# A change to a kernel

A Trainium2 kernel in raw Bass. Each change is traced through the code before it is run; then its result is given, and at the end why.

## The inputs

From the reference program:

~~~python
D_MODEL = 1024
BATCH = 1
SEQ = 1024
DEPTH = 1
DEC_BATCH = 8
DEC_SEQ = 4
PAST_LEN = 2048
PAGE_SIZE = 128
HEAD_DIM = 64
N_ATT_HEADS = 8
ATT_DIM = N_ATT_HEADS * HEAD_DIM
CONV_DIM = D_MODEL - ATT_DIM
CONV_WIDTH = 3
MIX_IN = 3 * ATT_DIM + 3 * CONV_DIM
SPLITS = (ATT_DIM, 2 * ATT_DIM, 3 * ATT_DIM, 3 * ATT_DIM + CONV_DIM, 3 * ATT_DIM + 2 * CONV_DIM)
DILATED_PATTERNS = ((128, 1), (512, 4), (2048, 16))
ATT_WINDOW_MAX = 2048
Q_BLOCK = 128
N_BUCKETS = 32
MAX_DISTANCE = 2048
N_GROUPS = 4
EXPERTS_PER_GROUP = 8
N_EXPERTS = N_GROUPS * EXPERTS_PER_GROUP
TOP_K = 2
D_EXPERT = 256
D_PLE = 256
EPS = 1e-6
NEG = -1e30
kernel_name = "hybrid_dilated_attn_shortconv_hmoe_step"
_drawn_inputs = setup_inputs
def setup_inputs(seed: int = 0) -> dict:
    key = jax.random.key(seed)
    ks = jax.random.split(key, 26)
    f32 = jnp.float32
    w_buf = min(ATT_WINDOW_MAX, PAST_LEN)
    def nrm(k, shape, scale):
        return scale * jax.random.normal(k, shape, f32)
    def gain(k, shape):
        return 1.0 + 0.1 * jax.random.normal(k, shape, f32)
    return {
        "x_prompt": nrm(ks[0], (BATCH, SEQ, D_MODEL), 1.0),
        "x_sample": nrm(ks[1], (DEC_BATCH, DEC_SEQ, D_MODEL), 1.0),
        "cache_k": nrm(ks[2], (DEPTH, DEC_BATCH, w_buf, N_ATT_HEADS, HEAD_DIM), 1.0),
        "cache_v": nrm(ks[3], (DEPTH, DEC_BATCH, w_buf, N_ATT_HEADS, HEAD_DIM), 1.0),
        "state_conv": nrm(ks[4], (DEPTH, DEC_BATCH, CONV_WIDTH - 1, CONV_DIM), 1.0),
        "p_prompt": nrm(ks[5], (DEPTH, BATCH, SEQ, D_PLE), 1.0),
        "p_sample": nrm(ks[6], (DEPTH, DEC_BATCH, DEC_SEQ, D_PLE), 1.0),
        "rel_bias": nrm(ks[7], (N_BUCKETS, N_ATT_HEADS), 0.5),
        "g_mix": gain(ks[8], (DEPTH, D_MODEL)),
        "w_in": nrm(ks[9], (DEPTH, D_MODEL, MIX_IN), D_MODEL ** -0.5),
        "q_gain": gain(ks[10], (DEPTH, HEAD_DIM)),
        "k_gain": gain(ks[11], (DEPTH, HEAD_DIM)),
        "conv_w": nrm(ks[12], (DEPTH, CONV_WIDTH, CONV_DIM), CONV_WIDTH ** -0.5),
        "g_out_att": gain(ks[13], (DEPTH, ATT_DIM)),
        "g_out_conv": gain(ks[14], (DEPTH, CONV_DIM)),
        "w_out": nrm(ks[15], (DEPTH, D_MODEL, D_MODEL), D_MODEL ** -0.5),
        "g_ffn": gain(ks[16], (DEPTH, D_MODEL)),
        "w_router_group": nrm(ks[17], (DEPTH, D_MODEL, N_GROUPS), D_MODEL ** -0.5),
        "w_router_expert": nrm(ks[18], (DEPTH, D_MODEL, N_EXPERTS), D_MODEL ** -0.5),
        "w_gate": nrm(ks[19], (DEPTH, N_EXPERTS, D_MODEL, D_EXPERT), D_MODEL ** -0.5),
        "w_up": nrm(ks[20], (DEPTH, N_EXPERTS, D_MODEL, D_EXPERT), D_MODEL ** -0.5),
        "w_down": nrm(ks[21], (DEPTH, N_EXPERTS, D_EXPERT, D_MODEL), D_EXPERT ** -0.5),
        "g_ple": gain(ks[22], (DEPTH, D_MODEL)),
        "w_ple_gate": nrm(ks[23], (DEPTH, D_MODEL, D_MODEL), D_MODEL ** -0.5),
        "w_ple_proj": nrm(ks[24], (DEPTH, D_PLE, D_MODEL), D_PLE ** -0.5),
    }
def setup_inputs(seed=0):
    import zlib
    import numpy as np
    out = dict(_drawn_inputs(seed))
    spreads = {}
    factors = {'g_ple': 4.103}
    for name, (base, spread) in spreads.items():
        noise = np.random.default_rng([zlib.crc32(name.encode()), seed]).standard_normal(out[name].shape)
        drawn = base * np.exp(spread * noise) if base else spread * noise
        out[name] = __import__('jax').numpy.asarray(drawn.astype(out[name].dtype))
    for name, factor in factors.items():
        out[name] = (out[name] * factor).astype(out[name].dtype)
    return out
~~~

## The kernel

This version passes the check below. Parts that the changes do not touch are left out, as marked.

~~~python
import math
from contextlib import ExitStack
import numpy as np
import concourse.bass as bass
from concourse import mybir
F32 = mybir.dt.float32
I32 = mybir.dt.int32
BF16 = mybir.dt.bfloat16
ALU = mybir.AluOpType
ACT = mybir.ActivationFunctionType
AX = mybir.AxisListType
P = 128
D = 1024
# ... lines 14 to 16 left out
PT = SEQ // P
TILES = PT + 1
# ... lines 19 to 24 left out
DC = D // P
# ... lines 26 to 29 left out
GROUPS, EPG = 4, 8
NE = GROUPS * EPG
FE = 256
PLE = 256
# ... lines 34 to 39 left out
NOV = 16
NBLK = NE + NOV
NTH = -(-TOK // CAP)
ZLEN = 1152
RG = GROUPS + NE
# ... lines 45 to 52 left out
def constants():
# ... lines 54 to 83 left out
    misc[:, 0:NE] = np.arange(NE)
    misc[:, NE:NE + NTH - 1] = CAP * np.arange(1, NTH)
    misc[:SAMP, 63] = 1.0
    c["c_misc"] = misc
    tok = (P * np.arange(TILES)[None, :] + r[:, None])
    code = np.stack([np.stack([tok, kk * TOK + tok], -1) for kk in range(2)], 2)
    c["c_code"] = code.astype(np.int32).reshape(P, TILES * 4)
    c["c_blk"] = np.tile(np.arange(NOV, dtype=np.float32)[None, :], (P, 1))
    return c
class Tile:
    def __init__(self, t, u, k, rows=P):
        self.t, self.u, self.k, self.rows = t, u, k, rows
        self.first = isinstance(t, int) and t == 0
        self.early = isinstance(t, int) and t < 2
T = TILES
USES = ((TILES + 1) // 2, TILES // 2)
# ... lines 100 to 102 left out
def fixed(t):
    return Tile(t, t % 2, t // 2, P if t < PT else SAMP)
def over_tiles(eng, step):
    step(None, fixed(0), fixed(1))
# ... lines 107 to 109 left out
    step(fixed(6), fixed(7), fixed(8))
    step(fixed(7), fixed(8), None)
def waits_end(eng, seen):
    eng.sem_inc(seen, 1)
def rows_of(prompt, sample, a):
    return sample if a.rows == SAMP else prompt[bass.ds(a.t * P, P), :]
# ... lines 116 to 119 left out
def _build(nc, I, O, ctx):
    sem_cache = {}
    def S(name):
        if name not in sem_cache:
            sem_cache[name] = ctx.enter_context(nc.semaphore(name))
        return sem_cache[name]
# ... lines 126 to 130 left out
    list_dram = nc.dram_tensor("list_dram", [CAP * NBLK, 2], I32).ap()
# ... lines 132 to 145 left out
    gmix = sb("gmix", DC)
# ... lines 147 to 159 left out
    xT = view(R1, 0, DC, TOK)
    wA = view(R1, 8448, DC, 3 * AD)
    wB = [R1[:, 20736 + 3072 * s:20736 + 3072 * (s + 1)].rearrange("p (a b c) -> p a b c", a=DC, b=3) for s in range(2)]
    QT = view(R2, 0, NG, SEQ)
    KT = view(R2, 4096, NG, SEQ)
    V = view(R2, 8192, TILES, H, DH + 1)
# ... lines 166 to 176 left out
    xTs = [view(R4, 1024 * s, DC, P) for s in range(2)]
# ... lines 178 to 190 left out
    att = view(R1, 22016, TILES, AD)
# ... lines 192 to 205 left out
    w_rt = view(R1, 10240, DC, RG)
    x_re = [view(R1, 10528 + 1024 * s, D) for s in range(2)]
    m_st = [view(R1, 12576 + 1024 * s, D) for s in range(2)]
    mT = [view(R1, 14624 + 1024 * s, DC, P) for s in range(2)]
# ... lines 210 to 213 left out
    h = view(R1, 0, TILES, D)
# ... lines 215 to 220 left out
    r_ms, r_h1, r_h2, r_t, r_tot, r_rank, r_a = (scratch(T, NE) for _ in range(7))
    r_cum = scratch(T + 1, NE)
    r_big = scratch(NE, NTH - 1)
    r_ov = scratch(4, NE)
    r_bb = scratch(NOV, NE)
# ... lines 226 to 229 left out
    pos_i = sb("pos_i", 2 * TILES, I32)
    code = sb("code", 4 * TILES, I32)
# ... lines 232 to 234 left out
    lg = sb("lg", TILES * RG)[:, :].rearrange("p (t c) -> p t c", t=TILES)
    SLOTS = [R4[:, 0:6144], R2[:, 0:6144], R1[:, 9216:15360], R1[:, 15360:21504]]
    wg = [s[:, 0:2048].rearrange("p (c f) -> p c f", c=DC) for s in SLOTS]
    wu = [s[:, 2048:4096].rearrange("p (c f) -> p c f", c=DC) for s in SLOTS]
    wd = [s[:, 4096:6144].rearrange("p (c f) -> p c f", c=2) for s in SLOTS]
    xg = [R3[0:CAP, 1024 * s:1024 * (s + 1)] for s in range(2)]
    xgT = [view(R3, 2048 + DC * CAP * s, DC, CAP) for s in range(2)]
# ... lines 242 to 244 left out
    lists = sb("lists", 2 * NBLK, I32)
# ... lines 246 to 248 left out
    hnT = [view(R1, 17408 + 1024 * s, DC, P) for s in range(2)]
    gs = [view(R1, 19456 + 1024 * s, D) for s in range(2)]
    ot = [view(R2, 1024 * s, D) for s in range(2)]
    w_pp = view(R2, 2048, 2, D)
    p_in = [view(R2, 4096 + 256 * s, PLE) for s in range(2)]
    pT = [view(R2, 4608 + 256 * s, 2, P) for s in range(2)]
    junkH = R2[:, 5120:5120 + 512].bitcast(BF16)
    w12 = sb("w12", 2 * TILES)[:, :].rearrange("p (k t) -> p k t", k=2)
# ... lines 257 to 265 left out
    bank = [ctx.enter_context(nc.psum_tensor(f"pair{i}", [P, 1024], F32)) for i in range(4)]
    bk = [bank[i // 2][:, 512 * (i % 2):512 * (i % 2) + 512] for i in range(8)]
    w_in_r = I["w_in"][0].rearrange("(p c) n -> p c n", c=DC)
    w_conv_r = I["w_in"][0].rearrange("(p c) (s q m) -> p c s q m", c=DC, s=6, m=P)
    wg_r = I["w_gate"][0].rearrange("e (p c) f -> e p (c f)", c=DC)
    wu_r = I["w_up"][0].rearrange("e (p c) f -> e p (c f)", c=DC)
# ... lines 272 to 278 left out
    def _(sp):
# ... lines 280 to 282 left out
        const(gmix[:, :], I["g_mix"][0].rearrange("(p c) -> p c", c=DC))
        def load_x(a):
            if not a.early:
                sp.wait_ge(S("xT_full"), 2 * a.t - 2)
            sp.dma_start(x_in[a.u][0:a.rows, :], rows_of(xp, xs, a)).then_inc(S(f"in{a.u}"), 16)
        load_x(fixed(0))
# ... lines 289 to 308 left out
        load_x(fixed(1))
# ... lines 310 to 312 left out
        over_tiles(sp, lambda prev, cur, nxt: load_x(nxt) if prev is not None and nxt is not None else None)
# ... lines 314 to 318 left out
        sp.wait_ge(S("prj_full"), 3 * TILES)
# ... lines 320 to 351 left out
            sp.dma_start(w_out[:, c, :], I["w_out"][0].rearrange("(c p) n -> p c n", p=P)[:, c, :]).then_inc(S("wout_in"), 16)
        sp.wait_ge(S("sample_done"), 2)
        sp.wait_ge(S("v_out"), 16 * TILES)
        sp.dma_start(gffn, I["g_ffn"][0:1, :].broadcast_to([P, D])).then_inc(S("wout_in"), 16)
        sp.dma_start(w_rt[:, :, 0:GROUPS], I["w_router_group"][0].rearrange("(p c) n -> p c n", c=DC)).then_inc(S("wout_in"), 16)
        sp.dma_start(w_rt[:, :, GROUPS:RG], I["w_router_expert"][0].rearrange("(p c) n -> p c n", c=DC)).then_inc(S("wout_in"), 16)
        sp.dma_start(gple, I["g_ple"][0:1, :].broadcast_to([P, D])).then_inc(S("gple_in"), 16)
        def load_x2(a):
            if not a.early:
                sp.wait_ge(S("h_done"), 2 * a.t - 2)
            sp.dma_start(x_re[a.u][0:a.rows, :], rows_of(xp, xs, a)).then_inc(S(f"in{a.u}"), 16)
        def load_expert(e, s):
            sp.dma_start(SLOTS[s][:, 0:2048], wg_r[e]).then_inc(S(f"w_in{s}"), 16)
            sp.dma_start(SLOTS[s][:, 2048:4096], wu_r[e]).then_inc(S(f"w_in{s}"), 16)
            sp.dma_start(SLOTS[s][:, 4096:6144], wd_r[e]).then_inc(S(f"w_in{s}"), 16)
        load_x2(fixed(0))
        load_expert(0, 0)
        over_tiles(sp, lambda prev, cur, nxt: load_x2(nxt) if nxt is not None else None)
        sp.wait_ge(S("logits_done"), TILES)
        sp.wait_ge(S("out0"), 32 * USES[0])
        sp.wait_ge(S("out1"), 32 * USES[1])
        for s in range(1, 4):
            load_expert(s, s)
        with sp.Fori(0, NE // 4 - 1) as i:
            for s in range(4):
                sp.wait_ge(S("y_full"), 8 * i + 2 * s + 2)
                load_expert(4 * i + 4 + s, s)
        sp.wait_ge(S("routed"), 1)
        for c in range(DC):
            sp.dma_start(w_pg[c], I["w_ple_gate"][0].rearrange("(p c) n -> p c n", c=DC)[:, c, :]).then_inc(S("wpg_in"), 16)
        sp.wait_ge(S("y_full"), 2 * NE)
        over = sp.value_load(small_i[0:1, 0:1], min_val=0, max_val=NOV)
        with sp.If(over > 0):
            for s in range(4):
                load_expert(sp.value_load(ov_e[0:1, s:s + 1], min_val=0, max_val=NE - 1), s)
            with sp.Fori(1, NOV // 4) as i:
                for s in range(4):
                    sp.wait_ge(S("y_full"), 2 * NE + 8 * i + 2 * s - 6)
                    load_expert(sp.value_load(ov_e[0:1, bass.ds(4 * i + s, 1)], min_val=0, max_val=NE - 1), s)
# ... lines 391 to 400 stand in the diff
                sp.wait_ge(S("pT_full"), a.t - 1)
            lo = y_dram[SEQ:TOK, :] if a.rows == SAMP else y_dram[bass.ds(a.t * P, P), :]
# ... lines 403 to 410 stand in the diff
    def _(pool):
        pool.memset(relbd, 0.0).then_inc(S("relbd_zero"), 1)
        pool.memset(eps, EPS).then_inc(S("ones_set"), 1)
        pool.memset(V[:, :, :, DH:DH + 1], 1.0).then_inc(S("ones_set"), 1)
        pool.memset(ones[:, :], 1.0).then_inc(S("ones_set"), 1)
        pool.memset(lists[0:CAP, :], 4 * TOK).then_inc(S("lists_set"), 1)
        pool.wait_ge(S("lists_set"), 1)
        pool.dma_start(list_dram.rearrange("(s b) c -> s (b c)", b=NBLK), lists[0:CAP, :]).then_inc(S("list_blank"), 16)
        pool.wait_ge(S("bias_done"), 3)
        pool.dma_start(brev, bp).then_inc(S("brev_out"), 16)
        def xt_copy(a):
            pool.wait_ge(S("xT_done"), 2 * a.t + 2)
            pool.tensor_copy(xT[:, :, bass.ds(a.t * P, a.rows)], xTs[a.u][:, :, 0:a.rows]).then_inc(S("xT_kept"), 1)
        def store_kv(a):
            kd = rows_of(O[2], O[5], a)
            vd = rows_of(O[3], O[6], a)
            pool.wait_ge(S("qk_norm"), a.t + 1)
            pool.dma_start(kd, qk[a.u][0:a.rows, AD:2 * AD]).then_inc(S(f"out{a.u}"), 16)
            pool.wait_ge(S("prj_free"), 3 * a.t + 3)
            pool.dma_start(vd.rearrange("r (h d) -> r h d", h=H), V[0:a.rows, a.t, :, 0:DH]).then_inc(S("v_out"), 16)
        def step(prev, cur, nxt):
            if nxt is not None:
                xt_copy(nxt)
            store_kv(cur)
        xt_copy(fixed(0))
        over_tiles(pool, step)
        pool.wait_ge(S("prj_full"), 3 * TILES)
        pool.wait_ge(S("qkT_full"), 2 * TILES)
        pool.wait_ge(S("out0"), 16 * USES[0])
        pool.wait_ge(S("out1"), 16 * USES[1])
        pool.wait_ge(S("xT_kept"), TILES)
        pool.memset(u_p[:, 0:2], 0.0).then_inc(S("pad_zero"), 1)
        pool.wait_ge(S("new_done"), 1)
        pool.dma_start(O[4], new_out[0:2, :]).then_inc(S("new_out"), 16)
        pool.dma_start(O[7], new_out[2:18, :]).then_inc(S("new_out"), 16)
        def copies(a):
            if not a.early:
                pool.wait_ge(S("oC_full"), 2 * a.t - 2)
                pool.wait_ge(S("ss"), a.t + T - 1)
# ... lines 450 to 457 left out
        def step_e(prev, cur, nxt):
            if nxt is not None:
                copies(nxt)
            store_m(cur)
        copies(fixed(0))
# ... lines 463 to 467 left out
        for k in range(2):
            pool.wait_ge(S("pos_done"), k + 1)
            for t in range(TILES):
                n = P if t < PT else SAMP
                pool.indirect_dma_start(out=list_dram, out_offset=bass.IndirectOffsetOnAxis(ap=pos_i[0:n, TILES * k + t:TILES * k + t + 1], axis=0),
                                        in_=code[0:n, 4 * t + 2 * k:4 * t + 2 * k + 2], in_offset=None,
                                        bounds_check=CAP * NBLK - 1, oob_is_err=False).then_inc(S("list_out"), 16)
        pool.wait_ge(S("list_out"), 16 * 2 * TILES)
        pool.dma_start(lists[0:CAP, :], list_dram.rearrange("(s b) c -> s (b c)", b=NBLK)).then_inc(S("lists_in"), 16)
        pool.wait_ge(S("lists_in"), 16)
        pool.wait_ge(S("out0"), 32 * USES[0])
        pool.wait_ge(S("out1"), 32 * USES[1])
# ... lines 480 to 489 left out
        def scatter(n, u, k):
# ... lines 491 to 494 left out
            pool.wait_ge(S("rows_done"), 2 * n + 2)
# ... lines 496 to 499 left out
        def exchange(first, count):
            for n in range(4):
                gather(first + n, n % 2)
            for u in range(2):
                gather(first + 4 + u, u)
                scatter(first + u, u, first // 2)
            with pool.Fori(first // 2 + 1, (first + count) // 2 - 2) as i:
# ... lines 507 to 509 left out
            for n in range(4):
                scatter(first + count - 4 + n, n % 2, (first + count - 4 + n) // 2)
            for u in range(2):
                pool.wait_ge(S(f"rows_out{u}"), 16 * (first + count) // 2)
        exchange(0, NE)
        over = pool.value_load(small_i[0:1, 0:1], min_val=0, max_val=NOV)
        with pool.If(over > 0):
            exchange(NE, NOV)
        pool.end_ifs()
        def store(a):
            pool.wait_ge(S("out_done"), a.t + 1)
            pool.dma_start(rows_of(O[0], O[1], a), ot[a.u][0:a.rows, :]).then_inc(S(f"out{a.u}"), 16)
        over_tiles(pool, lambda prev, cur, nxt: store(cur))
        pool.wait_ge(S("out0"), 48 * USES[0])
        pool.wait_ge(S("out1"), 48 * USES[1])
        pool.wait_ge(S("v_out"), 16 * TILES)
        pool.wait_ge(S("new_out"), 32)
    @block.scalar
    def _(act):
# ... lines 529 to 531 left out
        def square_x(a):
            act.wait_ge(S(f"in{a.u}"), 16 * (a.k + 1))
            if not a.first:
# ... lines 535 to 543 left out
        def evac_qkv(a):
# ... lines 545 to 549 left out
            act.activation(qk[a.u][0:n, 0:AD], bk[4][0:n, :], ACT.Copy).then_inc(S("prj_free"), 1)
            act.wait_ge(S("prj_full"), 3 * a.t + 2)
            act.activation(qk[a.u][0:n, AD:2 * AD], bk[5][0:n, :], ACT.Copy).then_inc(S("prj_free"), 1)
            act.wait_ge(S("prj_full"), 3 * a.t + 3)
            act.activation(V[0:n, a.t, :, 0:DH], bk[6][0:n, :].rearrange("p (h d) -> p h d", h=H), ACT.Copy).then_inc(S("prj_free"), 1)
            act.wait_ge(S("prj_free"), 3 * a.t + 2)
            if not a.first:
# ... lines 557 to 560 left out
        def evac_qkT(a):
# ... lines 562 to 570 left out
            act.activation(dk, bk[3].rearrange("p (g n) -> p g n", g=NG)[:, :, 0:n], ACT.Copy).then_inc(S("qkT_done"), 1)
        square_x(fixed(0))
        scale_x(fixed(0))
        def step(prev, cur, nxt):
            if nxt is not None:
                square_x(nxt)
                scale_x(nxt)
            evac_qkv(cur)
            if prev is not None:
                evac_qkT(prev)
        over_tiles(act, step)
        evac_qkT(fixed(8))
        for q in range(CC):
            for j, (lo, n) in enumerate(((0, 512), (512, 512), (SEQ, SAMP))):
# ... lines 585 to 587 left out
                if q == 0 and j == 0:
                    act.wait_ge(S("xT_kept"), TILES)
                    act.wait_ge(S("prj_full"), 3 * TILES)
# ... lines 591 to 637 left out
        def square_att(a):
            act.wait_ge(S("at_copied"), a.t + 1)
            if not a.first:
# ... lines 641 to 654 left out
                act.wait_ge(S("xT_full"), 2 * (a.t + T) + j + 1)
                act.activation(mT[a.u][:, 4 * j:4 * j + 4, 0:n],
                               bk[5 + j].rearrange("p (g n) -> p g n", g=4)[:, :, 0:n], ACT.Copy).then_inc(S("mT_done"), 1)
        def step_e(prev, cur, nxt):
            if nxt is not None:
                square_att(nxt)
            if prev is not None:
                evac_mT(prev)
            square_h(cur)
        square_att(fixed(0))
        over_tiles(act, step_e)
        evac_mT(fixed(8))
        act.wait_ge(S("r_shift"), 2)
        act.activation(r_ge, r_ge, ACT.Exp).then_inc(S("r_exp"), 1)
        act.activation(r_e2, r_e2, ACT.Exp).then_inc(S("r_exp"), 1)
        def block_act(n, u, k):
            act.wait_ge(S("gu_full"), n + 1)
            gbank = bk[2 + u][:, 0:4 * CAP].rearrange("p (s j n) -> p s j n", s=2, j=2)
            act.activation(sg[u], gbank[:, 0], ACT.Silu).then_inc(S("silu"), 1)
            act.wait_ge(S("y_full"), 2 * n + 1)
            if not (isinstance(n, int) and n < 2):
                act.wait_ge(S(f"rows_out{u}"), 16 * k)
            act.activation(yo[u][:, 0:512], bk[4 + 2 * u][0:CAP, :], ACT.Copy).then_inc(S("rows_done"), 1)
            act.wait_ge(S("y_full"), 2 * n + 2)
            act.activation(yo[u][:, 512:1024], bk[5 + 2 * u][0:CAP, :], ACT.Copy).then_inc(S("rows_done"), 1)
        block_act(0, 0, 0)
        block_act(1, 1, 0)
        with act.Fori(1, NE // 2) as i:
            for u in range(2):
                block_act(2 * i + u, u, i)
        over = act.value_load(small_i[0:1, 0:1], min_val=0, max_val=NOV)
        with act.If(over > 0):
            with act.Fori(NE // 2, NBLK // 2) as i:
                for u in range(2):
                    block_act(2 * i + u, u, i)
        act.end_ifs()
        def square_f(a):
            act.wait_ge(S("h2_done"), a.t + 1)
            act.activation(junkH[0:a.rows, :], h2[a.u][0:a.rows, :], ACT.Square,
# ... lines 694 to 704 stand in the diff
                               bk[j].rearrange("p (g n) -> p g n", g=4)[:, :, 0:n], ACT.Copy).then_inc(S("mT_done"), 1)
        def gate(a):
            n = a.rows
            for j in range(2):
                act.wait_ge(S("gate_full"), 2 * a.t + j + 1)
                if j == 0 and not a.early:
                    act.wait_ge(S("out_done"), a.t - 1)
                act.activation(gs[a.u][0:n, 512 * j:512 * j + 512], bk[2 + j][0:n, :], ACT.Sigmoid).then_inc(S("gate_done"), 1)
        def step_h(prev, cur, nxt):
            if nxt is not None:
# ... lines 715 to 721 stand in the diff
    @block.vector
    def _(dve):
        dve.wait_ge(S("const_in"), 16 * NCONST)
        for j in range(3):
            dve.wait_ge(S("bias_full"), j + 1)
            c = slice(384 * j, 384 * j + 384)
            dve.tensor_tensor(bp[:, c], bk[4 + j][0:H, 0:384], logp[:, c], ALU.add).then_inc(S("bias_done"), 1)
        dve.wait_ge(S("bias_full"), 4)
        dve.tensor_tensor(bias_s[:, 0:512], bk[2], bias_s[:, 0:512], ALU.add).then_inc(S("bias_done"), 1)
        dve.wait_ge(S("bias_full"), 5)
        dve.tensor_tensor(bias_s[:, 512:SK], bk[3][:, 0:SK - 512], bias_s[:, 512:SK], ALU.add).then_inc(S("bias_done"), 1)
        dve.tensor_tensor(bias_new[:, :], bk[3][:, SK - 512:SK - 512 + 2 * SAMP], bias_new[:, :], ALU.add).then_inc(S("bias_done"), 1)
        dve.wait_ge(S("bias_full"), 6)
        dve.tensor_copy(stT[:, :], bk[7][:, 0:64]).then_inc(S("bias_done"), 1)
        dve.wait_ge(S("relbd_in"), 16 * 5)
        dve.tensor_scalar(gqk[:, 0:DH], gqk[:, 0:DH], DH ** -0.5, None, ALU.mult).then_inc(S("gq_done"), 1)
        def rstd(a):
            n, u = a.rows, a.u
            dve.wait_ge(S("ms"), a.t + 1)
            dve.reciprocal(rs_x[0:n, u:u + 1], ms_x[0:n, u:u + 1]).then_inc(S("rs_done"), 1)
        def evac_xT(a):
            n = a.rows
            if not a.early:
                dve.wait_ge(S("prj_full"), 3 * a.t - 3)
                dve.wait_ge(S("xT_kept"), a.t - 1)
            for j in range(2):
                dve.wait_ge(S("xT_full"), 2 * a.t + j + 1)
                ins = dve.tensor_tensor(xTs[a.u][:, 4 * j:4 * j + 4, 0:n],
                                        bk[j].rearrange("p (g n) -> p g n", g=4)[:, :, 0:n],
                                        gmix[:, 4 * j:4 * j + 4].unsqueeze(2).broadcast_to([P, 4, n]), ALU.mult)
                ins.then_inc(S("xT_done"), 1)
        def qk_norm(a):
            n, u = a.rows, a.u
            dve.wait_ge(S("qk_sq"), a.t + 1)
            dve.tensor_reduce(hd_s[0:n, :], qk_sq[0:n, :].rearrange("p (h d) -> p h d", d=DH), AX.X, ALU.add).then_inc(S("hd_sum"), 1)
            dve.wait_ge(S("mean"), a.t + 1)
            dve.reciprocal(hd_q[0:n, :], hd_r[0:n, :]).then_inc(S("rstd"), 1)
            dve.wait_ge(S("rstd"), a.t + 1)
            v = qk[u][0:n, :].rearrange("p (h d) -> p h d", d=DH)
# ... lines 761 to 765 left out
        def step(prev, cur, nxt):
            if nxt is not None:
                rstd(nxt)
                evac_xT(nxt)
            qk_norm(cur)
        dve.wait_ge(S("gq_done"), 1)
        rstd(fixed(0))
        evac_xT(fixed(0))
# ... lines 774 to 777 left out
        for q in range(CC):
            if q == 0:
                dve.wait_ge(S("qkT_full"), 2 * TILES)
                dve.wait_ge(S("out0"), 16 * USES[0])
                dve.wait_ge(S("out1"), 16 * USES[1])
                dve.wait_ge(S("xT_kept"), TILES)
# ... lines 784 to 809 left out
            if q == 0:
                dve.wait_ge(S("hd_sum"), TILES)
# ... lines 812 to 826 left out
        dve.tensor_copy(ssc[0:SAMP, PT:TILES], bk[7][0:SAMP, PT:TILES]).then_inc(S("ssc"), 1)
        dve.wait_ge(S("ssc"), 4)
        dve.reciprocal(rc, rc).then_inc(S("ssc"), 1)
        dve.wait_ge(S("qkT_done"), TILES)
# ... lines 831 to 913 left out
        def residual(a):
            n, u = a.rows, a.u
            dve.wait_ge(S(f"in{u}"), 16 * (a.k + 1 + USES[u]))
# ... lines 917 to 928 left out
        def make_m(a):
# ... lines 930 to 933 left out
            if not a.early:
                dve.wait_ge(S("xT_full"), 2 * (a.t + T) - 2)
                dve.wait_ge(S(f"out{u}"), 16 * (a.k + USES[u]))
# ... lines 937 to 942 left out
        def step_e(prev, cur, nxt):
            if nxt is not None:
                ra_of(nxt)
                evac_atT(nxt)
            residual(cur)
            make_m(cur)
            if prev is not None:
                take_logits(prev)
# ... lines 951 to 953 left out
        ra_of(fixed(0))
        evac_atT(fixed(0))
        over_tiles(dve, step_e)
        take_logits(fixed(8))
        dve.wait_ge(S("logits_done"), TILES)
# ... lines 959 to 964 left out
        G2, EE = GROUPS, NE
        iota = misc[:, 0:NE]
# ... lines 967 to 1002 left out
        th = misc[:, NE:NE + NTH - 1]
# ... lines 1004 to 1017 left out
        then(dve.tensor_scalar(ov_e[:, :], r_be, float(NE - 1), None, ALU.min))
        then(dve.tensor_copy(small_i[:, 0:1], incl[:, EE - 1:EE]))
        for k, hot in enumerate((r_h1, r_h2)):
# ... lines 1021 to 1030 left out
            then(dve.tensor_tensor(r_bs, r_bs, r_c, ALU.add))
            then(dve.tensor_scalar(r_bs, r_bs, float(NE - 1), None, ALU.add))
            then(dve.tensor_tensor(r_x, idx, r_bs, ALU.subtract))
            then(dve.tensor_tensor(r_x, r_x, r_z, ALU.mult))
            then(dve.tensor_tensor(r_bs, r_bs, r_x, ALU.add))
            then(dve.scalar_tensor_tensor(r_x, r_s, float(NBLK), r_bs, ALU.mult, ALU.add))
            then(dve.tensor_copy(pos_i[:, TILES * k:TILES * k + TILES], r_x))
            dve.tensor_copy(small_i[:, 1:2], small_i[:, 0:1]).then_inc(S("pos_done"), 1)
        dve.wait_ge(S("r_exp"), 2)
        then(dve.tensor_reduce(r_gw, r_ge, AX.X, ALU.add))
        then(dve.tensor_scalar(r_x, r_e2, 1.0, None, ALU.add))
        then(dve.tensor_tensor(r_gw, r_gw, r_x, ALU.mult))
        then(dve.reciprocal(w12[:, 0, :], r_gw))
        then(dve.tensor_tensor(w12[:, 1, :], w12[:, 0, :], r_e2, ALU.mult))
        dve.tensor_copy(small_i[:, 2:3], small_i[:, 0:1]).then_inc(S("routed"), 1)
        def take_rows(n, u):
            if not (isinstance(n, int) and n < 2):
                dve.wait_ge(S("gu_full"), n - 1)
            for j in range(2):
                dve.wait_ge(S("rowsT_full"), 2 * n + j + 1)
                dve.tensor_copy(xgT[u][:, 4 * j:4 * j + 4, :], bk[j][:, 0:4 * CAP].rearrange("p (g n) -> p g n", g=4)
                                ).then_inc(S("rowsT_done"), 1)
        def hidden(n, u):
            dve.wait_ge(S("silu"), n + 1)
            gbank = bk[2 + u][:, 0:4 * CAP].rearrange("p (s j n) -> p s j n", s=2, j=2)
            dve.tensor_tensor(hT[u], gbank[:, 1], sg[u], ALU.mult).then_inc(S("hidden"), 1)
        def experts(first, count):
            take_rows(first, 0)
            with dve.Fori(first // 2, (first + count) // 2 - 1) as i:
                take_rows(2 * i + 1, 1)
                hidden(2 * i, 0)
                take_rows(2 * i + 2, 0)
                hidden(2 * i + 1, 1)
            take_rows(first + count - 1, 1)
            hidden(first + count - 2, 0)
            hidden(first + count - 1, 1)
        experts(0, NE)
        over = dve.value_load(small_i[0:1, 0:1], min_val=0, max_val=NOV)
        with dve.If(over > 0):
            experts(NE, NOV)
# ... lines 1071 to 1077 stand in the diff
                                     ALU.mult, ALU.add).then_inc(S("scaled"), 1)
            dve.wait_ge(S("scaled"), a.t + T + 1)
            dve.scalar_tensor_tensor(h2[u][0:n, :], y1[u][0:n, :], w12[0:n, 1, bass.ds(a.t, 1)], h2[u][0:n, :],
                                     ALU.mult, ALU.add).then_inc(S("h2_done"), 1)
            dve.wait_ge(S("ms"), a.t + 2 * T + 1)
            dve.reciprocal(rsf[0:n, u:u + 1], msf[0:n, u:u + 1]).then_inc(S("rstd"), 1)
            dve.wait_ge(S("rstd"), a.t + 2 * T + 1)
            dve.scalar_tensor_tensor(hn[u][0:n, :], h2[u][0:n, :], rsf[0:n, u:u + 1], gple[0:n, :],
                                     ALU.mult, ALU.mult).then_inc(S("hn_done"), 1)
        def finish(a):
            n, u = a.rows, a.u
            if not a.early:
                dve.wait_ge(S(f"out{u}"), 16 * (a.k + 2 * USES[u]))
            for j in range(2):
                c = slice(512 * j, 512 * j + 512)
                dve.wait_ge(S("pp_full"), 2 * a.t + j + 1)
                dve.wait_ge(S("gate_done"), 2 * a.t + j + 1)
                dve.tensor_tensor(ot[u][0:n, c], bk[4 + j][0:n, :], gs[u][0:n, c], ALU.mult).then_inc(S("ple_done"), 1)
            dve.wait_ge(S("ple_done"), 2 * a.t + 2)
            dve.tensor_tensor(ot[u][0:n, :], ot[u][0:n, :], h2[u][0:n, :], ALU.add).then_inc(S("out_done"), 1)
        def step_h(prev, cur, nxt):
            if nxt is not None:
                combine(nxt)
            finish(cur)
        dve.wait_ge(S("gple_in"), 16)
        combine(fixed(0))
        over_tiles(dve, step_h)
    @block.tensor
    def _(pe):
        mm = pe.matmul
        pe.wait_ge(S("const_in"), 16 * NCONST)
        pe.wait_ge(S("relbd_in"), 16 * 5)
        for j in range(3):
            mm(bk[4 + j][0:H, 0:384], relp, hotp[:, 384 * j:384 * j + 384], start=True, stop=True).then_inc(S("bias_full"), 1)
        mm(bk[2], relbd, hots[:, 0:512], start=True, stop=True).then_inc(S("bias_full"), 1)
        mm(bk[3][:, 0:SK + 2 * SAMP - 512], relbd, hots[:, 512:SK + 2 * SAMP], start=True, stop=True).then_inc(S("bias_full"), 1)
        for q in range(CC):
            last = pe.transpose(bk[7][:, 16 * q:16 * q + 16], st_in[:, P * q:P * q + P], ident[0:16, 0:16])
        last.then_inc(S("bias_full"), 1)
        def trans_x(a):
            n = a.rows
            pe.wait_ge(S("xn"), a.t + 1)
            if not a.first:
                pe.wait_ge(S("xT_done"), 2 * a.t)
            for j in range(2):
                for c in range(4 * j, 4 * j + 4):
                    last = pe.transpose(bk[j][:, P * (c % 4):P * (c % 4) + n], x_in[a.u][0:n, c:D:DC], ident[0:n, 0:n])
                last.then_inc(S("xT_full"), 1)
        def project(a, part):
            n = a.rows
            if part == 0:
                pe.wait_ge(S("xT_done"), 2 * a.t + 2)
            if a.first:
                pe.wait_ge(S(f"wA_in{part}"), 16)
            else:
                pe.wait_ge(S("prj_free"), 3 * a.t + part - 2)
            for c in range(DC):
                last = mm(bk[4 + part][0:n, :], xTs[a.u][:, c, 0:n], wA[:, c, AD * part:AD * part + AD],
                          start=(c == 0), stop=(c == DC - 1))
            last.then_inc(S("prj_full"), 1)
        def trans_qk(a):
            n = a.rows
            pe.wait_ge(S("qk_norm"), a.t + 1)
            if not a.first:
                pe.wait_ge(S("qkT_free"), a.t)
            for g in range(NG):
                last = pe.transpose(bk[2][:, P * g:P * g + n], qk[a.u][0:n, P * g:P * g + P], ident[0:n, 0:n])
            last.then_inc(S("qkT_full"), 1)
            if not a.first:
                pe.wait_ge(S("qkT_done"), a.t)
            for g in range(NG):
                last = pe.transpose(bk[3][:, P * g:P * g + n], qk[a.u][0:n, AD + P * g:AD + P * g + P], ident[0:n, 0:n])
            last.then_inc(S("qkT_full"), 1)
        pe.wait_ge(S("bias_done"), 7)
        trans_x(fixed(0))
        def step(prev, cur, nxt):
            project(cur, 0)
            project(cur, 1)
            if nxt is not None:
                trans_x(nxt)
            project(cur, 2)
# ... lines 1159 to 1170 stand in the diff
                use = 3 * q + j
                for which, full, b in ((2, "cC_full", use % 2), (0, "ch_full", 2 + use % 2), (1, "cB_full", 4 + j)):
                    if which == 2 and use >= 2:
                        pe.wait_ge(S("cC_done"), use - 1)
                    if which == 0 and use >= 2:
# ... lines 1176 to 1181 stand in the diff
        pe.wait_ge(S("unew"), 2 * CC)
        pe.wait_ge(S("cC_done"), 3 * CC)
        for q in range(CC):
            last = pe.transpose(bk[0][0:18, P * q:P * q + P], u_new[:, 18 * q:18 * q + 18], ident[:, :])
        last.then_inc(S("new_full"), 1)
        pe.wait_ge(S("y_sum"), CC)
        for t in range(TILES):
            n = P if t < PT else SAMP
            last = mm(bk[7][0:n, t:t + 1], y_sum[:, P * t:P * t + n], ones[:, 0:1], start=True, stop=True)
        last.then_inc(S("ssc_full"), 1)
        pe.wait_ge(S("new_done"), 1)
        pe.wait_ge(S("ssc"), 3)
        pe.wait_ge(S("u_done"), 3 * CC)
        pe.wait_ge(S("y_done"), 3 * CC)
        with pe.Fori(0, 2) as it:
            for pp in range(2):
                base = 32 * it + 16 * pp
                t_use = [0]
                def score(n):
                    hh, i = ORDER[n]
                    lo, w = 64 * hh, P * (i + 1)
                    if n == 0:
                        pe.wait_ge(S("qst"), 6 * it + 3 * pp + 3)
                    pe.wait_ge(S("scored"), base + (n - 1 if n >= 2 else 0))
                    for c0 in range(0, w, 512):
                        m = min(512, w - c0)
                        last = mm(bank[n % 2][:, c0:c0 + m], qst[pp][lo:lo + 64, P * i:P * i + P],
                                  kst[pp][lo:lo + 64, c0:c0 + m], start=True, stop=True)
                    last.then_inc(S("s_full"), 1)
                def trans_p(n):
                    hh, i = ORDER[n]
                    pe.wait_ge(S("exp_done"), base + n + 1)
                    for j0 in range(0, i + 1, 4):
                        m = min(4, i + 1 - j0)
                        if t_use[0] >= 2:
                            pe.wait_ge(S("tp_free"), 48 * it + 24 * pp + t_use[0] - 1)
                        else:
                            pe.wait_ge(S("tp_free"), 48 * it + 24 * pp)
                        for j in range(m):
                            last = pe.transpose(bk[4 + t_use[0] % 2][:, P * j:P * j + P], Eb[n % 2][:, P * (j0 + j):P * (j0 + j) + P], ident[:, :])
                        last.then_inc(S("tp_full"), 1)
                        t_use[0] += 1
                    return t_use[0]
# ... lines 1225 to 1238 left out
                for n in range(16):
                    uses = trans_p(n)
# ... lines 1241 to 1301 left out
        def trans_att(a):
            n = a.rows
            pe.wait_ge(S("at_copied"), a.t + 1)
            if not a.first:
# ... lines 1306 to 1309 left out
        def out_att(a):
            n = a.rows
            pe.wait_ge(S("atT_done"), a.t + 1)
            for j in range(2):
                if not a.first:
# ... lines 1315 to 1318 left out
        def out_conv(a):
            n = a.rows
            pe.wait_ge(S("y_copied"), a.t + 1)
            for j in range(2):
                if not a.first:
# ... lines 1324 to 1327 left out
        def router(a):
            n = a.rows
            pe.wait_ge(S("m_done"), a.t + 1)
            for j in range(2):
                for c in range(4 * j, 4 * j + 4):
                    last = pe.transpose(bk[5 + j][:, P * (c % 4):P * (c % 4) + n], m_st[a.u][0:n, c:D:DC], ident[0:n, 0:n])
                last.then_inc(S("xT_full"), 1)
        def logits(a):
            n = a.rows
            pe.wait_ge(S("mT_done"), 2 * a.t + 2)
            if not a.first:
                pe.wait_ge(S("logits_done"), a.t)
            for c in range(DC):
                last = mm(bk[7][0:n, 0:RG], mT[a.u][:, c, 0:n], w_rt[:, c, :], start=(c == 0), stop=(c == DC - 1))
            last.then_inc(S("lg_full"), 1)
        def step_e(prev, cur, nxt):
            out_att(cur)
            if nxt is not None:
                trans_att(nxt)
            if prev is not None:
                router(prev)
            out_conv(cur)
            if prev is not None:
                logits(prev)
# ... lines 1352 to 1354 left out
        trans_att(fixed(0))
        over_tiles(pe, step_e)
        router(fixed(8))
        logits(fixed(8))
        pe.wait_ge(S("r_sum"), 1)
        av = r_a.rearrange("p t e -> p (t e)")
        mm(bk[0][:, 0:TILES * NE], ones[:, :], av, start=True, stop=True).then_inc(S("rank_full"), 1)
        mm(bk[1][:, 0:TILES * NE], tri[:, :], av, start=True, stop=True).then_inc(S("rank_full"), 1)
        pe.wait_ge(S("routed"), 1)
        def trans_rows(n, u, k):
            pe.wait_ge(S(f"rows_in{u}"), 16 * (k + 1))
            for j in range(2):
                for c in range(4 * j, 4 * j + 4):
                    last = pe.transpose(bk[j][:, CAP * (c % 4):CAP * (c % 4) + CAP], xg[u][:, c:D:DC], ident[0:CAP, 0:CAP])
                last.then_inc(S("rowsT_full"), 1)
        def up(n, u, s, k4):
            pe.wait_ge(S("rowsT_done"), 2 * n + 2)
            pe.wait_ge(S(f"w_in{s}"), 48 * (k4 + 1))
            for w, side in ((wg[s], 0), (wu[s], 1)):
                for j in range(2):
                    for c in range(DC):
                        last = mm(bk[2 + u][:, CAP * (2 * side + j):CAP * (2 * side + j) + CAP], w[:, c, j:FE:2], xgT[u][:, c, :],
                                  start=(c == 0), stop=(c == DC - 1))
            last.then_inc(S("gu_full"), 1)
        def down(n, u, s):
            pe.wait_ge(S("hidden"), n + 1)
            for j in range(2):
                if not (isinstance(n, int) and n < 2):
                    pe.wait_ge(S("rows_done"), 2 * n - 3 + j)
                for q in range(2):
                    last = mm(bk[4 + 2 * u + j][0:CAP, :], hT[u][:, q, :], wd[s][:, q, 512 * j:512 * j + 512], start=(q == 0), stop=(q == 1))
                last.then_inc(S("y_full"), 1)
        def turn(i, s, begin=False, final=False):
            n = 4 * i + s
            up(n, s % 2, s, i)
            if not final:
                trans_rows(n + 1, 1 - s % 2, 2 * i + (s + 1) // 2)
            if not begin:
                down(n - 1, 1 - s % 2, (s - 1) % 4)
            if final:
                down(n, s % 2, s)
        for s in range(4):
            if s == 0:
                trans_rows(0, 0, 0)
            turn(0, s, begin=(s == 0))
        with pe.Fori(1, NE // 4 - 1) as i:
            for s in range(4):
                turn(i, s)
        for s in range(4):
            turn(NE // 4 - 1, s, final=(s == 3))
        over = pe.value_load(small_i[0:1, 0:1], min_val=0, max_val=NOV)
        with pe.If(over > 0):
            trans_rows(NE, 0, NE // 2)
            for s in range(4):
                turn(NE // 4, s, begin=(s == 0))
            with pe.Fori(NE // 4 + 1, NBLK // 4 - 1) as i:
                for s in range(4):
                    turn(i, s)
# ... lines 1413 to 1426 stand in the diff
                    pe.wait_ge(S("mT_done"), 2 * (a.t + T) + j - 1)
# ... lines 1428 to 1434 stand in the diff
                if not a.first:
                    pe.wait_ge(S("ple_done"), 2 * a.t + j - 1)
# ... lines 1437 to 1442 stand in the diff
                    pe.wait_ge(S("gate_done"), 2 * a.t + j - 1)
                for c in range(DC):
# ... lines 1445 to 1455 stand in the diff
def kernel(**inputs):
    import concourse.bacc as bacc
    from concourse.bass_utils import run_bass_kernel_spmd as run
    nc = bacc.Bacc("TRN2", target_bir_lowering=False, num_devices=1)
    arrays, I = {}, {}
    for name, a in list(inputs.items()) + list(constants().items()):
        a = np.ascontiguousarray(a)
        arrays[f"in_{name}"] = a
        I[name] = nc.dram_tensor(f"in_{name}", a.shape, mybir.dt.from_np(a.dtype), kind="ExternalInput").ap()
    full = [nc.dram_tensor(f"out_{i}", shape, F32, kind="ExternalOutput").ap() for i, shape in enumerate(OUTS)]
    O = [full[0][0], full[1].rearrange("b t d -> (b t) d"),
         full[2][0, 0].rearrange("s h d -> s (h d)"), full[3][0, 0].rearrange("s h d -> s (h d)"), full[4][0, 0],
         full[5][0].rearrange("b t h d -> (b t) (h d)"), full[6][0].rearrange("b t h d -> (b t) (h d)"),
         full[7][0].rearrange("b j c -> (b j) c")]
    build(nc, I, O)
    r = run(nc, [arrays], core_ids=[0])
    return tuple(r.results[0][f"out_{i}"] for i in range(len(OUTS)))
~~~

## The check

Each version is built for the chip and then run in the instruction-level simulator with its race detector on. The run must end, and the outputs must be finite and agree with the reference within bounds. A version can fail by a data race, a semaphore race, a deadlock, NaN or inf, wrong values, a read of memory that it has not written, or a refusal by the build. The simulator fills memory that was never written with NaN and refuses most reads of bytes that still belong to an earlier tile.

## Change 1, to the kernel above

~~~diff
--- before.py
+++ after.py
@@ -391,10 +391,14 @@
             for u in range(2):
                 sp.wait_ge(S(f"rows_out{u}"), 16 * NBLK // 2)
         sp.end_ifs()
+        for c in range(2):
+            sp.dma_start(w_pp[:, c, :], I["w_ple_proj"][0].rearrange("(p c) n -> p c n", c=2)[:, c, :]).then_inc(S("wpp_in"), 16)
+        def load_p(a):
+            sp.dma_start(p_in[a.u][0:a.rows, :],
+                         rows_of(I["p_prompt"][0, 0], I["p_sample"][0].rearrange("b t d -> (b t) d"), a)).then_inc(S(f"p_in{a.u}"), 16)
+        load_p(fixed(0))
         for u in range(2):
             sp.wait_ge(S(f"rows_out{u}"), 16 * NE // 2)
-        for c in range(2):
-            sp.dma_start(w_pp[:, c, :], I["w_ple_proj"][0].rearrange("(p c) n -> p c n", c=2)[:, c, :]).then_inc(S("wpg_in"), 16)
         def load_h(a):
             if not a.early:
                 sp.wait_ge(S("h2_done"), a.t - 1)
@@ -403,8 +407,8 @@
             hi = y_dram[TOK + SEQ:2 * TOK, :] if a.rows == SAMP else y_dram[TOK:2 * TOK, :][bass.ds(a.t * P, P), :]
             sp.dma_start(y0[a.u][0:a.rows, :], lo).then_inc(S(f"in{a.u}"), 16)
             sp.dma_start(y1[a.u][0:a.rows, :], hi).then_inc(S(f"in{a.u}"), 16)
-            sp.dma_start(p_in[a.u][0:a.rows, :],
-                         rows_of(I["p_prompt"][0, 0], I["p_sample"][0].rearrange("b t d -> (b t) d"), a)).then_inc(S(f"in{a.u}"), 16)
+            if not a.first:
+                load_p(a)
         load_h(fixed(0))
         over_tiles(sp, lambda prev, cur, nxt: load_h(nxt) if nxt is not None else None)
     @block.gpsimd
@@ -694,11 +698,13 @@
                            accum_out=ssf[0:a.rows, a.u:a.u + 1]).then_inc(S("ss"), 1)
             act.wait_ge(S("ss"), a.t + 2 * T + 1)
             root(msf[0:a.rows, a.u:a.u + 1], ssf[0:a.rows, a.u:a.u + 1], D).then_inc(S("ms"), 1)
-        def evac_hnT(a):
+        def evac_pT(a):
             n = a.rows
             act.wait_ge(S("pT_full"), a.t + 1)
             act.activation(pT[a.u][:, :, 0:n], bk[6][:, 0:2 * P].rearrange("p (g n) -> p g n", g=2)[:, :, 0:n],
                            ACT.Copy).then_inc(S("pT_done"), 1)
+        def evac_hnT(a):
+            n = a.rows
             for j in range(2):
                 act.wait_ge(S("xT_full"), 2 * (a.t + 2 * T) + j + 1)
                 act.activation(hnT[a.u][:, 4 * j:4 * j + 4, 0:n],
@@ -715,7 +721,9 @@
                 square_f(nxt)
             gate(cur)
             if nxt is not None:
+                evac_pT(nxt)
                 evac_hnT(nxt)
+        evac_pT(fixed(0))
         square_f(fixed(0))
         evac_hnT(fixed(0))
         over_tiles(act, step_h)
@@ -1071,7 +1079,7 @@
         dve.end_ifs()
         def combine(a):
             n, u = a.rows, a.u
-            dve.wait_ge(S(f"in{u}"), 48 * (a.k + 1) + 32 * USES[u])
+            dve.wait_ge(S(f"in{u}"), 32 * (a.k + 1) + 32 * USES[u])
             if not a.early:
                 dve.wait_ge(S("out_done"), a.t - 1)
             dve.scalar_tensor_tensor(h2[u][0:n, :], y0[u][0:n, :], w12[0:n, 0, bass.ds(a.t, 1)], h[0:n, a.t, :],
@@ -1159,12 +1167,9 @@
             if prev is not None:
                 trans_qk(prev)
         over_tiles(pe, step)
-        trans_qk(fixed(8))
         pe.wait_ge(S("ones_set"), 3)
         pe.wait_ge(S("xT_kept"), TILES)
         pe.wait_ge(S("xT_done"), 2 * TILES)
-        pe.wait_ge(S("qkT_done"), TILES)
-        pe.wait_ge(S("prj_free"), 3 * TILES)
         for q in range(CC):
             pe.wait_ge(S(f"wB_in{q % 2}"), 16 * (q // 2 + 1))
             for j, (lo, n) in enumerate(((0, 512), (512, 512), (SEQ, SAMP))):
@@ -1176,6 +1181,10 @@
                         pe.wait_ge(S("u_done"), use - 1)
                     if which == 1 and q >= 1:
                         pe.wait_ge(S("y_done"), 3 * (q - 1) + j + 1)
+                    if which == 0 and use == 0:
+                        trans_qk(fixed(8))
+                        pe.wait_ge(S("qkT_done"), TILES)
+                        pe.wait_ge(S("prj_free"), 3 * TILES)
                     for c in range(DC):
                         last = mm(bk[b][:, 0:n], wB[q % 2][:, c, which, :], xT[:, c, lo:lo + n], start=(c == 0), stop=(c == DC - 1))
                     last.then_inc(S(full), 1)
@@ -1413,14 +1422,16 @@
             for s in range(4):
                 turn(NBLK // 4 - 1, s, final=(s == 3))
         pe.end_ifs()
-        def trans_h(a):
-            n = a.rows
-            pe.wait_ge(S(f"in{a.u}"), 48 * (a.k + 1) + 32 * USES[a.u])
+        def trans_p(a):
+            n = a.rows
+            pe.wait_ge(S(f"p_in{a.u}"), 16 * (a.k + 1))
             if not a.first:
                 pe.wait_ge(S("pT_done"), a.t)
             for q in range(2):
                 last = pe.transpose(bk[6][:, P * q:P * q + n], p_in[a.u][0:n, q:PLE:2], ident[0:n, 0:n])
             last.then_inc(S("pT_full"), 1)
+        def trans_h(a):
+            n = a.rows
             pe.wait_ge(S("hn_done"), a.t + 1)
             for j in range(2):
                 if not a.first:
@@ -1428,7 +1439,7 @@
                 for c in range(4 * j, 4 * j + 4):
                     last = pe.transpose(bk[j][:, P * (c % 4):P * (c % 4) + n], hn[a.u][0:n, c:D:DC], ident[0:n, 0:n])
                 last.then_inc(S("xT_full"), 1)
-        def gates(a):
+        def embed(a):
             n = a.rows
             pe.wait_ge(S("pT_done"), a.t + 1)
             for j in range(2):
@@ -1437,6 +1448,8 @@
                 for q in range(2):
                     last = mm(bk[4 + j][0:n, :], pT[a.u][:, q, 0:n], w_pp[:, q, 512 * j:512 * j + 512], start=(q == 0), stop=(q == 1))
                 last.then_inc(S("pp_full"), 1)
+        def gates(a):
+            n = a.rows
             pe.wait_ge(S("mT_done"), 2 * (a.t + T) + 2)
             for j in range(2):
                 if not a.first:
@@ -1445,11 +1458,17 @@
                     last = mm(bk[2 + j][0:n, :], hnT[a.u][:, c, 0:n], w_pg[c][:, 512 * j:512 * j + 512], start=(c == 0), stop=(c == DC - 1))
                 last.then_inc(S("gate_full"), 1)
         def step_h(prev, cur, nxt):
+            if prev is not None:
+                embed(cur)
             gates(cur)
             if nxt is not None:
+                trans_p(nxt)
                 trans_h(nxt)
+        trans_p(fixed(0))
+        pe.wait_ge(S("wpp_in"), 32)
+        embed(fixed(0))
         trans_h(fixed(0))
-        pe.wait_ge(S("wpg_in"), 16 * (DC + 2))
+        pe.wait_ge(S("wpg_in"), 16 * DC)
         over_tiles(pe, step_h)
 OUTS = [(1, SEQ, D), (NB, NT, D), (1, 1, SEQ, H, DH), (1, 1, SEQ, H, DH), (1, 1, 2, CD),
         (1, NB, NT, H, DH), (1, NB, NT, H, DH), (1, NB, 2, CD)]
~~~

### Trace

1. The diff, in order.
 - SP: the `w_pp` load moves ahead of the `rows_out` waits and uses semaphore `wpp_in`. A new `load_p` fills `p_in[a.u]` (R2 columns 4096 on) with `p_in{u}`, and tile 0 is loaded before the same waits.
 - SP `load_h`: the `p_in` DMA no longer counts on `in{u}`; `load_p(a)` runs if `not a.first`.
 - ACT: `evac_hnT` is split into `evac_pT` (reads bk[6], writes pT) and the rest; `evac_pT(fixed(0))` goes first.
 - DVE `combine`: 48 becomes 32 per use.
 - PE projection: `trans_qk(fixed(8))` and the waits on `qkT_done` and `prj_free` move after the first cC matmul group.
 - PE tail: `trans_h` splits into `trans_p` (bk[6]) and `trans_h`; `gates` splits into `embed` (bk[4], bk[5]) and `gates`; the order changes and `wpg_in` drops to 16 * DC.

2. Early DMA into R2. Does `w_pp` (R2 2048 to 4096) or `p_in[0]` (4096 to 4352) overwrite expert weights? `SLOTS[1]` is R2 0 to 6144, so the overlap is real. Before the moved DMAs, SP has `sp.wait_ge(S("y_full"), 2 * NE)`, which is 64. `down` increments `y_full` twice per block, so 64 is the last matmul of block 31. By the Trainium skill's TensorE page, matmuls complete in program order, so every weight read of the 32 experts is over. If the overflow branch is taken, SP waits inside it for `rows_out{u}` at 16 * NBLK // 2 = 384, after all 48 blocks. The slot reuse is ordered on both paths.

3. Counts. `in{u}` takes 16 * USES from `load_x` and 16 * USES from `load_x2`, so 32 * USES in all, then 32 per `load_h`. `combine` at k = 0 waits 32 + 32 * USES; tile 8 (u 0, k 4) waits 160 + 160 = 320, the total for five uses. `p_in{u}`: tile 0 gives 16, tile 2 gives 32, and `trans_p` waits 16 * (k + 1). `wpp_in` gets 2 * 16 = 32, as awaited, and `wpg_in` gets 16 * 8. All agree.

4. `p_in` reuse. `load_p(2)` overwrites the buffer of tile 0; `load_h` still has `sp.wait_ge(S("pT_full"), a.t - 1)`, here 1, met when the transposes of tile 0 are done. At tile 8 it is 7, i.e. tile 6. The buffer is free each time.

5. Projection hunk. Does the first cC group collide? It writes bk[0] (use 0), freed by `xT_done` at 2 * TILES = 18, which is kept ahead of it. `trans_qk(8)` writes bk[2] and bk[3] under its own `qkT_free` and `qkT_done` waits. ch of use 0 goes to bk[2] and cB to bk[4], both after the moved waits on `qkT_done` 9 and `prj_free` 27. ACT runs `evac_qkT(8)` before any cC evacuation, and PE issues `trans_qk(8)` without needing a cC evacuation, so there is no cycle. The hunk holds.

6. Order of the tail. PE runs `trans_p(0)`, `embed(0)`, `trans_h(0)`, then `gates(0)`, `trans_p(1)`, `trans_h(1)`, `embed(1)`, `gates(1)`. ACT runs `evac_pT(0)`, `square_f(0)`, `evac_hnT(0)`, then `square_f(1)`, `gate(0)`, `evac_pT(1)`, `evac_hnT(1)`. DVE runs `combine(0)`, `combine(1)`, `finish(0)`. `embed(1)` waits `ple_done` 1 and 2, which `finish(0)` gives after `pp_full` and `gate_done` 2, both already produced. `embed(fixed(0))` is called once and `step_h` skips it when `prev` is None, so each tile is embedded once. For pT[0], tile 2 is written after `pT_full` 3, issued by PE after `embed(0)`. No deadlock appears at the first, a middle or the last tile.

7. PSUM at the entry to the tail. Who used bk[6] last before `trans_p(0)`? In `down`, the bank is `bk[4 + 2 * u + j]`; block 31 has u = 1, so j = 0 writes bk[6] and j = 1 writes bk[7]. ACT reads it in `block_act`: `act.activation(yo[u][:, 0:512], bk[4 + 2 * u][0:CAP, :], ACT.Copy)`, after `y_full` 63, giving `rows_done` 63. ACT also first waits `rows_out1` there, so this copy may start late.

8. What holds PE back? `trans_p(0)` waits only `p_in0` at 16, since the `pT_done` wait is under `if not a.first`. That DMA is issued by SP after `y_full` 64. `y_full` 64 implies that `down(31)`, j = 1, passed `rows_done` 2 * 31 - 3 + 1 = 60, i.e. ACT has finished block 29. `rows_done` 63 is not implied. The old code waited `in{u}` of `load_h(0)`, behind `rows_out{u}` at 16 * NE // 2 = 256; each scatter behind that count waits `rows_done` 2 * n + 2, so 64 for block 31. The chain is gone from the new path.

9. Could another edge close it? PE between `turn(7, 3, final=True)` and `trans_p(0)` has the `value_load` and the skipped `If`; neither waits on ACT. SP's `routed` wait is older still. The only rescue is the overflow branch, whose `rows_out` waits of 384 cover its last blocks. With 2112 assignments over 32 experts, the mean is 66 per expert. CAP's definition is left out; NOV = 16 fits CAP = 128, because two experts holding all 1056 tokens each would give 8 extra blocks apiece. Normally drawn router weights should not take an expert to twice the mean, so `over` is most likely 0 and the branch skipped.

10. With the branch skipped, the PE transposes of `p_in[0]` write bk[6] columns 0 to 255 while ACT's copy of bk[6] for block 31 is unordered with them. The Trainium skill's PSUM page says a TensorE write and a ScalarE read of one bank and quadrant at the same time are a collision, and the transposes also overwrite the bytes being copied. DMA latency may separate them in time, but no semaphore does.

11. Banks 4 and 5 for `embed(0)`: it waits `pT_done` 1, which ACT gives after all its block copies in its strict FIFO order. These are covered, so bk[6] stands alone.

12. Forecast: slot reuse, counts and the projection move hold up. The missing order between ACT's last bk[6] copy and PE's first `trans_p` is the fault met first, a data race on PSUM. The remaining doubt is the overflow branch, which would hide it.

Verdict before the run: it fails with a data race (chance of passing: 8 in 100).

### Result

The version failed with a data race.

~~~text
PsumBankConflict: PSUM bank conflict (core 0): PE WRITE(pair3) and the earlier Activation READ(pair3) both use PSUM bank 6, partitions 0-31, and nothing orders them: the earlier instruction is Activation instruction #458 and engine PE is only synchronized with Activation instructions through #457.
Prior Instruction I-2178 : ACT Activation wait:S[rows_out1]>=R[Activation_tmp_2160] out=[dt.float32@R2_set+11264:[[12880, 128], [1, 512]]] in=[dt.float32@pair3_set:[[1024, 128], [1, 512]], 0, 1, 0] func=ActivationFunctionType.Copy  update:S[rows_done]++1
Current Instruction I-7636 :  PE Matmult wait:S[p_in0]>=16 out=[dt.float32@pair3_set:[[1024, 128], [1, 128]]] in=[dt.float32@ident_set:[[128, 128], [1, 128]], dt.float32@R2_set+4096:[[12880, 128], [2, 128]]] start_tensor_calc=True stop_tensor_calc=True is_transpose=True tile_size=(128, 128) tile_position=(0, 0) 
~~~

## Trying a fix

Steps 7 to 10 found this. Activation #458, waiting on rows_out1, is the pair3 half-row copy of block 31, bank 6; PE knows Activation only through #457, and its p_in0 >= 16 transpose writes that bank. The repair can make PE wait for rows_done from that copy.

~~~diff
--- before.py
+++ after.py
@@ -1465,4 +1465,5 @@
                 trans_p(nxt)
                 trans_h(nxt)
+        pe.wait_ge(S("rows_done"), 2 * NE)
         trans_p(fixed(0))
         pe.wait_ge(S("wpp_in"), 32)
~~~

ACT raises rows_done twice per block, so 64 follows both copies of block 31 and frees bk[6] before the first transpose. In the overflow branch 64 is already met, but p_in0 there follows the rows_out waits of 384, which cover block 47. ACT's last copies wait only for y_full and rows_out1, which need nothing from the PE tail, so no cycle arises. A second hidden fault in left-out views of the tail remains possible. Chance of passing: 90 in 100.

The patched version passed the check.

The run confirms that the wait for 64 closes the reported race; the patched version was not run on a chip. It cures the fault. Only the overlap of `trans_p(0)` with the last copies of block 31 is given up; the early loads stay. A count of 63 covers bk[6], since 64 is the bk[7] copy. A wait in SP before `load_p(fixed(0))` would also do, but holds the load. The forecast's cover of block 47 through 384 rests on left-out scatter lines, and a run that skips the overflow branch does not test it.

## Why change 1 failed

The rule is the Trainium skill's PSUM page: two engines on one bank and quadrant at once collide, and the hardware does not stall. Before the change, tile 0's `p_in` load counted on `in0`, behind SP's `rows_out{u}` waits of 256, so PE started after the copies. By that page, a chip raises `PSUM_COLLISION` if the two coincide, and the copy may read wrong data. DMA latency may let the copy finish first; if the transposes finish first instead, the copy reads their values in columns 0 to 255.

The trace in hindsight. The forecast was right, and steps 7 to 10 decided it. Step 9 inferred 128 for CAP, whose definition is left out; the copy in the message spans 128 partitions, which agrees. It took `over` as most likely 0; by that step the reported pair is unordered only if the branch was skipped, so the guess held. That step and step 8 also took the link from `rows_out{u}` back to `rows_done` from a scatter that is partly left out. The hunks of steps 5 and 6, the moved `trans_qk(fixed(8))` and the tail order, stand unchanged in the patched version, which passed with them in place. No second fault showed.

To carry over. When a load moves ahead of a wait, or its consumer moves to a new semaphore, list what the old wait implied about the consumer's PSUM bank: a semaphore saying that PE filled a bank does not say that ACT has read it.
